# A change to a kernel

A Trainium2 kernel in raw Bass. Each change is traced through the code before it is run; then its result is given, and at the end why.

## The inputs

From the reference program:

~~~python
D_MODEL = 2048
BATCH = 1
SEQ = 512
DEPTH = 1
DEC_BATCH = 8
DEC_SEQ = 4
PAST_LEN = 1024
PAGE_SIZE = 128
HEAD_DIM = 128
N_HEADS = D_MODEL // HEAD_DIM
N_KV_HEADS = N_HEADS // 4
GROUP = N_HEADS // N_KV_HEADS
Q_DIM = N_HEADS * HEAD_DIM
KV_DIM = N_KV_HEADS * HEAD_DIM
QKV_DIM = Q_DIM + 2 * KV_DIM
D_FF = 4 * D_MODEL
N_MIXERS = 2
N_FOX_LAYERS = (DEPTH + 1) // 2
FOX_Q_BLOCK = 128
MOBA_BLOCK = 256
MOBA_TOPK = 3
MOBA_Q_BLOCK = 32
FGATE_BIAS = 3.0
RMS_EPS = 1e-6
F32 = jnp.float32
kernel_name = "fox_moba_hybrid_decode_step"
_drawn_inputs = setup_inputs
def setup_inputs(seed: int = 0) -> dict:
    key = jax.random.key(seed)
    ks = jax.random.split(key, 20)
    n_pages = PAST_LEN // PAGE_SIZE
    n_used = DEC_BATCH * n_pages
    n_pool = n_used + n_used // 4
    nrm = jax.random.normal
    x_prompt = nrm(ks[0], (BATCH, SEQ, D_MODEL), F32)
    x_sample = nrm(ks[1], (DEC_BATCH, DEC_SEQ, D_MODEL), F32)
    cache_k = nrm(ks[2], (DEPTH, n_pool, PAGE_SIZE, N_KV_HEADS, HEAD_DIM), F32)
    cache_v = nrm(ks[3], (DEPTH, n_pool, PAGE_SIZE, N_KV_HEADS, HEAD_DIM), F32)
    cache_logf = jax.nn.log_sigmoid(FGATE_BIAS + nrm(ks[4], (N_FOX_LAYERS, n_pool, PAGE_SIZE, N_HEADS), F32))
    page_table = jax.random.permutation(ks[5], n_pool)[:n_used].reshape(DEC_BATCH, n_pages).astype(jnp.int32)
    attn_norm = 1.0 + 0.02 * nrm(ks[6], (DEPTH, D_MODEL), F32)
    w_qkv = nrm(ks[7], (DEPTH, D_MODEL, QKV_DIM), F32) * D_MODEL ** -0.5
    q_norm = 1.0 + 0.02 * nrm(ks[8], (DEPTH, HEAD_DIM), F32)
    k_norm = 1.0 + 0.02 * nrm(ks[9], (DEPTH, HEAD_DIM), F32)
    w_fgate = nrm(ks[10], (N_FOX_LAYERS, D_MODEL, N_HEADS), F32) * D_MODEL ** -0.5
    b_fgate = FGATE_BIAS + 0.1 * nrm(ks[11], (N_FOX_LAYERS, N_HEADS), F32)
    w_o = nrm(ks[12], (DEPTH, Q_DIM, D_MODEL), F32) * Q_DIM ** -0.5
    mlp_norm = 1.0 + 0.02 * nrm(ks[13], (DEPTH, D_MODEL), F32)
    w_up = nrm(ks[14], (DEPTH, D_MODEL, D_FF), F32) * D_MODEL ** -0.5
    w_down = nrm(ks[15], (DEPTH, D_FF, D_MODEL), F32) * D_FF ** -0.5
    return {"x_prompt": x_prompt, "x_sample": x_sample, "cache_k": cache_k, "cache_v": cache_v,
            "cache_logf": cache_logf, "page_table": page_table, "attn_norm": attn_norm, "w_qkv": w_qkv,
            "q_norm": q_norm, "k_norm": k_norm, "w_fgate": w_fgate, "b_fgate": b_fgate, "w_o": w_o,
            "mlp_norm": mlp_norm, "w_up": w_up, "w_down": w_down}
def setup_inputs(seed=0):
    import zlib
    import numpy as np
    out = dict(_drawn_inputs(seed))
    spreads = {}
    factors = {'attn_norm': 2.779, 'q_norm': 8.0, 'mlp_norm': 3.134}
    for name, (base, spread) in spreads.items():
        noise = np.random.default_rng([zlib.crc32(name.encode()), seed]).standard_normal(out[name].shape)
        drawn = base * np.exp(spread * noise) if base else spread * noise
        out[name] = __import__('jax').numpy.asarray(drawn.astype(out[name].dtype))
    for name, factor in factors.items():
        out[name] = (out[name] * factor).astype(out[name].dtype)
    return out
~~~

## The kernel

This version passes the check below. Parts that the changes do not touch are left out, as marked.

~~~python
from contextlib import ExitStack
import concourse.bass as bass
from concourse import mybir
F32 = mybir.dt.float32
F32R = mybir.dt.float32r
I32 = mybir.dt.int32
ACT = mybir.ActivationFunctionType
ALU = mybir.AluOpType
AX = mybir.AxisListType
P = 128
BIG = 1.0e30
def fox_layer(nc, x_prompt, x_sample, cache_k, cache_v, cache_logf, page_table, attn_norm, w_qkv, q_norm,
# ... lines 13 to 17 left out
    NH = cache_logf.shape[3]
# ... lines 19 to 22 left out
    T = SEQ + NS
    HALF = T // 2
    QT = SEQ // P
    TT = QT + 1
    KC = D // P
    UC = 8
# ... lines 29 to 34 left out
    NU = NH * QT
    NPS = 4
    TURN_LAG, VALUE_LAG = 3, 4
    PAGE_SLOT = [1 + n * 13 // 16 for n in range(NB * NPG)]
    LATE = NU - 2 * QT
# ... lines 40 to 42 left out
    with ExitStack() as ctx:
# ... lines 44 to 68 left out
        tmp_c, tmp_c_at, _ = at("tmp_c", [P, 2, T], F32)
# ... lines 70 to 126 left out
        d_diff, b22_raw = tmp_c[:, 1, 0:HALF], tmp_c[:, 1, HALF:T]
        t1_row, t2_row = tmp_c[:, 0, 0:HALF], tmp_c[:, 0, HALF:T]
# ... lines 129 to 151 left out
        rstd = tmp_c[:, 1, :]
# ... lines 153 to 243 left out
        rstd_ready = sem("rstd_ready")
# ... lines 245 to 309 left out
        s_outT = sem("s_outT")
        s_out = sem("s_out")
        mix_hi = sem("mix_hi")
        mix_lo = sem("mix_lo")
        d_made = sem("d_made")
        b22_scaled = sem("b22_scaled")
        b11_hi_made, b11_lo_made = sem("b11_hi_made"), sem("b11_lo_made")
        t1_hi_made, t1_lo_made = sem("t1_hi_made"), sem("t1_lo_made")
        b21_hi_made, b21_lo_made = sem("b21_hi_made"), sem("b21_lo_made")
        t2_made, t2_hi_made, t2_lo_made = sem("t2_made"), sem("t2_hi_made"), sem("t2_lo_made")
        n4_made, n4_hi_made, n4_lo_made = sem("n4_made"), sem("n4_hi_made"), sem("n4_lo_made")
        b22_hi_made, b22_lo_made = sem("b22_hi_made"), sem("b22_lo_made")
        t3_b22_made, t3_made, t3_hi_made, t3_lo_made = (sem("t3_b22_made"), sem("t3_made"), sem("t3_hi_made"),
                                                        sem("t3_lo_made"))
        quad_loaded = [sem(f"quad_loaded{i}") for i in range(4)]
        a_sum = sem("a_sum")
        a_hi = sem("a_hi")
        a_lo = sem("a_lo")
        a_used = sem("a_used")
        a_copy = sem("a_copy")
        a_add = sem("a_add")
        a_relu = sem("a_relu")
        a_sq = sem("a_sq")
        a_t = sem("a_t")
        u_stored = [sem(f"u_stored{i}") for i in range(7)]
        u_loaded, U_BASE = page_loaded[0:7], 16 * NB
        u_hi_made = sem("u_hi_made")
        u_lo_made = sem("u_lo_made")
        pair_loaded = [sem("pair_loaded0"), sem("pair_loaded1")]
        y_add = sem("y_add")
        y_turned = sem("y_turned")
        y_evac = sem("y_evac")
        y_stored = [sem("y_stored0"), sem("y_stored1")]
        U_K, U_Q, U_V, U_O, U_D = 0, 8, 40, 48, 80
        T_K, T_Q, T_V, T_O = 1, 5, 21, 25
        NQ = DFF // (2 * P)
        LAST = KC - 4
        P1, P2, P5, P4, P6, P3, P7 = range(7)
        QH = 14
        A21, A22, A11, A12 = range(4)
        C11, C12, C22, C21 = range(4)
        X, Z, Y, W = range(4)
        def w_half(w, r):
            return w[:, r // 2, (r % 2) * 4:(r % 2) * 4 + 4]
# ... lines 354 to 359 stand in the diff
        RND = KC // 2
        A_END = QH * NQ
        D1, D7, D6, D2, D5, D4, D3 = range(7)
        ADD_A, ADD_BD, ADD_W, ADD_F, ADD_ZX = range(5)
        U_T1, U_N4, U_B21, U_B22, U_B11, U_T2, U_T3 = range(7)
        PART = [U_B11, U_T3, U_T2, U_B21, U_T1, U_N4, U_B22]
        OPS = [slice(U_B11, U_T3 + 1), slice(U_T1, U_B22 + 1)]
        def part_of(tensors, part):
            return tensors[0][:, part - U_B11] if part >= U_B11 else tensors[1][:, part]
        assert UC == RND and NV == 4 * RND
        def down_sum(n):
            return {D1: w_raw[:, A11], D2: w_raw[:, A12], D4: w_raw[:, A22], D6: s_diff, D3: s_diff}.get(n, s_sum)
        def down_part(n, h):
            return down_sum(n)[:, 4 * h:4 * h + 4, :]
        def down_bank(v, b):
            return ps[:, 3 * (v % 2) + b, 0:HALF]
        def down_rows(v):
            m = 2 * (v % RND)
            return xT[:, m, :], xT[:, m + 1, :]
        def y_place(c):
            return y_last if c == KC - 1 else y_buf[c % 2]
        def down_arrived(v):
            return 16 * (NQ + v + 1 + max(0, v - (NV - UC)))
        def down_sums(v, n):
            return 4 * NQ + 4 * v + n
        def added(v, kind):
            return 5 * v + kind + 1
        def o_acc(m):
            return acc((2, 3, 0, 1)[m - LAST]) if m >= LAST else acc((T_O + m) % 2)
        def o_unit(m, half):
            return U_O + 2 * m + half if m < LAST else U_O + 2 * LAST + 4 * half + m - LAST
        w_f_v = w_fgate[0].rearrange("(k p) n -> p k n", p=P)
        w_qkv_v = w_qkv[0].rearrange("(k p) n -> p k n", p=P)
        w_o_v = w_o[0].rearrange("(k p) n -> p k n", p=P)
        w_up_v = w_up[0].rearrange("(k e p) n -> p e k n", p=P, e=2)
        w_down_v = w_down[0].rearrange("(k e p) n -> p e k n", p=P, e=2)
        kp = cache_k[0].rearrange("n p g d -> n p (g d)")
        vp = cache_v[0].rearrange("n p g d -> n p (g d)")
        def k_slot(p):
            return k_low[:, p, :] if p < 4 else k_high[:, p - 4, :]
        def page_numbers(engine, b):
            return [engine.value_load(pages[0:1, b * NPG + p:b * NPG + p + 1], min_val=0, max_val=NPOOL - 1)
                    for p in range(NPG)]
        block = ctx.enter_context(nc.Block())
        @block.sync
        def _(sp):
# ... lines 406 to 490 left out
            sp.wait_ge(tokc_made, 1)
            sp.dma_start(nf_prompt[0, 0].rearrange("(t p) h -> p t h", p=P), tokc[:, 0:QT, :]).then_inc(lf_stored, 16)
            sp.dma_start(nf_sample[0].rearrange("b i h -> (b i) h"), tokc[0:NS, QT, :]).then_inc(lf_stored, 16)
            for u in range(NU):
                if u >= 2 * QT and u % QT == 0 and u // QT + 1 < NH:
                    load_c_row(u // QT + 1)
                for n in pages_of(u):
                    b, p = n // NPG, n % NPG
                    if p == 0:
                        here = ahead
                        if b + 1 < NB:
                            ahead = page_numbers(sp, b + 1)
                    if n == NPG:
                        sp.wait_ge(kv_stored, 64)
                    load_v_page(b, p, here[p])
                    if b + 1 < NB:
                        load_k_page(b + 1, p, ahead[p])
                    if n == 1:
                        sp.wait_ge(kv_act, 3)
                        sp.wait_ge(kv_dve, 2)
                        sp.dma_start(nv_prompt[0, 0].rearrange("(t p) g d -> p t (g d)", p=P), v_tok[:]).then_inc(kv_stored, 16)
                        sp.dma_start(nv_sample[0].rearrange("b i g d -> (b i) (g d)"), v_new[:]).then_inc(kv_stored, 16)
                    if n == 3:
                        sp.wait_ge(kv_act, 5)
                        sp.wait_ge(kv_dve, 5)
                        sp.dma_start(nk_prompt[0, 0].rearrange("(t p) g d -> p t (g d)", p=P), k_tok[:, 0:QT, :]).then_inc(kv_stored, 16)
                        sp.dma_start(nk_sample[0].rearrange("b i g d -> (b i) (g d)"), k_tok[0:NS, QT, :]).then_inc(kv_stored, 16)
                for b in seq_at(u, 1):
                    if b + 2 < NB:
                        load_c_dec(b + 2)
            sp.wait_ge(pv_done, LATE)
            sp.wait_ge(kv_act, 6)
            def load_o(m, half):
                u = o_unit(m, half)
                load_unit(u // 4, u % 4, cols(w_o_v, half, m * P))
            for m in range(1, LAST):
                for half in range(2):
                    load_o(m, half)
            for half in range(2):
                for m in range(LAST, KC):
                    load_o(m, half)
            def load_factor(q, a):
                if q == 0:
                    sp.wait_ge(w_lo_made, U_D - 4 + (a - U_D) % 4 + 1)
# ... lines 535 to 541 stand in the diff
                sp.wait_ge(a_used, QH * (NQ - 1) + 2 * n + 2)
                part = PART[n]
                sp.wait_ge(u_stored[part], 16 * UC)
                sp.dma_start(part_of(d_raw, part)[:, 1], u_rows[0:UC, :, part, :].rearrange("k p t -> p k t")
                             ).then_inc(u_loaded[n], 16)
            def load_pair(v, late):
                pair = (v - 1 + UC) % NV
                ops = OPS[late]
                sp.wait_ge(a_used, A_END + QH * (v - 1) + (QH if late else 2 * D6 + 2))
                for part in range(ops.start, ops.stop):
                    sp.wait_ge(u_stored[part], 16 * (pair + 1))
                sp.dma_start(d_raw[late][:, :, 1, (v - 1) % UC, :], u_rows[pair, :, ops, :]).then_inc(pair_loaded[late], 16)
            def load_down(v, a):
                if v == 0:
                    if a == A22:
                        sp.wait_ge(a_lo, QH * (NQ - 1) + 2 * P4 + 2)
                    else:
                        sp.wait_ge(a_sum, 4 * (NQ - 1) + (4 if a == A12 else 3))
                elif a == A11:
                    sp.wait_ge(a_lo, A_END + QH * (v - 1) + 2 * D1 + 2)
                    sp.wait_ge(a_sum, down_sums(v - 1, 1))
                elif a == A21:
                    sp.wait_ge(a_sum, down_sums(v - 1, 3))
                elif a == A12:
                    sp.wait_ge(a_sum, down_sums(v - 1, 4))
                    sp.wait_ge(a_lo, A_END + QH * (v - 1) + 2 * D2 + 2)
                else:
                    sp.wait_ge(a_lo, A_END + QH * (v - 1) + 2 * D4 + 2)
                m, e = 2 * (v % RND) + (a in (A21, A22)), int(a in (A12, A22))
                for k0, k1 in ((v, min(v + UC, NV)), (0, v + UC - NV)):
                    if k1 > k0:
                        c0 = (k0 - v) % NV
                        sp.dma_start(w_raw[:, a, c0:c0 + k1 - k0], w_down_v[:, e, k0:k1, m * P:(m + 1) * P]
                                     ).then_inc(quad_loaded[a], 16)
            for a in (A11, A12, A21, A22):
                load_factor(0, a)
            for q in range(NQ - 1):
                for a in (A11, A21, A22, A12):
                    load_factor(q + 1, a)
            load_operand(0)
            load_operand(1)
            load_down(0, A11)
            load_down(0, A21)
            load_operand(2)
            load_down(0, A22)
            load_down(0, A12)
# ... lines 588 to 599 left out
            for v in range(NV):
# ... lines 601 to 603 left out
                if v == 0:
# ... lines 605 to 607 left out
                    load_down(1, A12)
                    load_down(1, A22)
                elif v + 1 < NV:
                    for a in (A11, A21, A12):
# ... lines 612 to 626 left out
        def _(pool):
# ... lines 628 to 680 left out
            def add_squares():
                for c in range(1, KC):
# ... lines 683 to 685 left out
                    nc.gpsimd.tensor_tensor(tmp_c[:, 0, :], tmp_c[:, 0, :], tmp_b[:, c % 2, :], ALU.add
# ... lines 687 to 724 left out
            for u in range(1, NU + 1):
# ... lines 726 to 756 left out
        def _(act):
# ... lines 758 to 797 left out
            def head_root(m):
# ... lines 799 to 801 left out
                nc.scalar.activation(halves(tmp_c[:, 0, :]), acc(2), ACT.Sqrt, bias=eps_t[:], scale=1.0 / HD
# ... lines 803 to 828 left out
                    kq_tile(i, k, U_Q, T_Q, NKV)
            split((U_V + 2) // 4, (U_V + 2) % 4)
            head_root(NKV + NH - 1)
            for u in range(U_V + 3, U_V + 2 * NKV):
                split(u // 4, u % 4)
            def take_kv(n):
                act.wait_ge(kv_turned, n + 1)
                nc.scalar.copy(*kv_move(n)).then_inc(kv_act, 1)
            def exps(u):
                n, t, w = unit_of(u)
                act.wait_ge(biased, u + 1)
                nc.scalar.activation(probs_of(u)[:, 0:w], probs_of(u)[:, 0:w], ACT.Exp, scale=-1.0,
                                     bias=nmax[:, u % NPS:u % NPS + 1], accum_out=rsum[:, u % NPS:u % NPS + 1]
                                     ).then_inc(exp_made, 1)
            def take_pT(u):
                n, t, w = unit_of(u)
                act.wait_ge(p_turned, u + 1)
                if u >= 2:
                    act.wait_ge(pv_done, u - 1)
                nc.scalar.copy(pT_of(u)[:, 0:w], ps[:, PT_BANK, 0:w]).then_inc(pT_made, 1)
            def take_out(h):
                act.wait_ge(pv_done, 2 * h + 2)
                nc.scalar.copy(kq[:, NKV + h // 2, (h % 2) * 2 * P:(h % 2 + 1) * 2 * P], ps[:, OUT_BANK, 0:2 * P]
                               ).then_inc(out_evac, 1)
            def take_kT(n):
                b, p = n // NPG, n % NPG
                act.wait_ge(k_turned, n + 1)
                if p % 4 == 0 and b:
                    act.wait_ge(half_scored, 2 * b + p // 4 - 1)
                nc.scalar.copy(kcT[:, p // 4, :, (p % 4) * P:(p % 4 + 1) * P],
                               ps[:, PAGE_BANK, :].rearrange("p (g n) -> p g n", g=NKV)).then_inc(kcT_act, 1)
            def s_exps(b):
                act.wait_ge(s_logit, 2 * b + 2)
                nc.scalar.activation(sprob[:, 0:PAST + DS], sprob[:, 0:PAST + DS], ACT.Exp, scale=-1.0,
                                     bias=s_nmax[:, b % 2], accum_out=s_rsum[:, b % 2]).then_inc(s_exp, 1)
            def take_spT(b):
                act.wait_ge(s_turned, b + 1)
                nc.scalar.copy(spT[:].rearrange("p n r -> p (n r)"), psf[:, SEQ_BANK * 512:(SEQ_BANK + 2) * 512]
                               ).then_inc(spT_made, 1)
            def mixed_hi(c):
                act.wait_ge(s_out, NB)
                act.wait_ge(out_evac, 2 * c + 2)
                nc.scalar.copy(act_hi[:, c, :], kq[:, NKV + c, :]).then_inc(mix_hi, 1)
            take_kv(0)
# ... lines 873 to 880 stand in the diff
                    take_kv(6 + 2 * u)
                if u == QT + 2:
                    act.wait_ge(kv_dve, 2)
                    act.wait_ge(cdiag_made, 1)
                    nc.scalar.copy(late_v, v_tok[:, :, (NKV - 1) * P:NKV * P]).then_inc(kv_act, 1)
# ... lines 886 to 891 stand in the diff
                    take_spT(b)
                if u >= VALUE_LAG and (u - VALUE_LAG) % 2:
                    take_out((u - VALUE_LAG) // 2)
                for c in range(NH):
                    if MIXED_SLOT[c] == u:
                        mixed_hi(c)
                if u == LATE + VALUE_LAG - 2:
                    act.wait_ge(p_turned, LATE - 2)
                    split(U_O // 4, U_O % 4)
                if u == LATE + VALUE_LAG:
                    act.wait_ge(p_turned, LATE)
                    split((U_O + 1) // 4, (U_O + 1) % 4)
                if u == NU + 1:
                    split((U_O + 2) // 4, (U_O + 2) % 4)
            mixed_hi(NH - 1)
            def o_square(m):
                act.wait_ge(acc_free[(T_O + m) % 2], (T_O + m) // 2 + 1)
                if m >= 3:
                    act.wait_ge(sq_added, m - 2)
                nc.scalar.activation(tmp_c[:, 0, :] if m == 0 else tmp_b[:, m % 2, :], xT[:, m, :], ACT.Square
                                     ).then_inc(sq_made, 1)
            def after_even(p):
                m = 2 * p
                o_square(m)
                if p == 0:
                    act.wait_ge(mix_lo, NH)
                nc.scalar.activation(b11_hi[:, p, :], xT[:, m, 0:HALF], ACT.Identity, scale=g_mlp[:, m:m + 1]
                                     ).then_inc(b11_hi_made, 1)
                act.wait_ge(d_made, p + 1)
                nc.scalar.activation(t1_hi[:, p, :], d_diff, ACT.Identity, scale=g_mlp[:, m:m + 1]
                                     ).then_inc(t1_hi_made, 1)
            def after_odd(p):
                m = 2 * p + 1
                act.wait_ge(acc_free[(T_O + m) % 2], (T_O + m) // 2 + 1)
                nc.scalar.activation(b21_hi[:, p, :], xT[:, m, 0:HALF], ACT.Identity, scale=g_mlp[:, m:m + 1]
                                     ).then_inc(b21_hi_made, 1)
                if p:
                    act.wait_ge(t2_made, p)
                nc.scalar.activation(b22_raw, xT[:, m, HALF:T], ACT.Identity, scale=g_mlp[:, m:m + 1]
                                     ).then_inc(b22_scaled, 1)
                o_square(m)
            def t2_cast(p):
                act.wait_ge(unit_used, U_D - 4)
                act.wait_ge(t2_made, p + 1)
                nc.scalar.copy(t2_hi[:, p, :], t2_raw[:, p, :]).then_inc(t2_hi_made, 1)
            def n4_cast(p):
                act.wait_ge(n4_made, p + 1)
                nc.scalar.copy(n4_hi[:, p, :], n4_raw[:, p, :]).then_inc(n4_hi_made, 1)
            def b22_cast(p):
                m = 2 * p + 1
                nc.scalar.activation(b22_hi[:, p, :], xT[:, m, HALF:T], ACT.Identity, scale=g_mlp[:, m:m + 1]
                                     ).then_inc(b22_hi_made, 1)
            def t3_cast(p):
                act.wait_ge(t3_made, p + 1)
                nc.scalar.copy(t3_hi[:, p, :], t3_raw[:, p, :]).then_inc(t3_hi_made, 1)
            def cast(q, n):
                if QH * q + n < 4:
                    act.wait_ge(unit_used, U_D - 1 + n // 2)
                else:
                    act.wait_ge(a_used, QH * q + n - 3)
                if n == 2 * P1:
                    act.wait_ge(quad_loaded[A11], 16 * (q + 1))
                elif n == 2 * P2:
                    act.wait_ge(quad_loaded[A12], 16 * (q + 1))
                elif n == 2 * P4:
                    act.wait_ge(quad_loaded[A22], 16 * (q + 1))
                elif n == 2 * P5:
                    act.wait_ge(a_sum, 4 * q + 1)
# ... lines 960 to 968 stand in the diff
                act.wait_ge(a_used, QH * q + 2 * done + 2)
                if q:
                    act.wait_ge(a_add, 4 * (q - 1) + freed)
                elif j == 0:
                    act.wait_ge(sq_added, KC - 1)
                nc.scalar.copy(c_buf[:, j], quad_bank(q, Y if j == 1 else X)).then_inc(a_copy, 1)
            def square_u(q, i):
                act.wait_ge(a_relu, 4 * q + i + 1)
                nc.scalar.activation(t_buf[:, i], t_buf[:, i], ACT.Square).then_inc(a_sq, 1)
            for m in range(LAST):
                for u in range(U_O + 2 * m + 2 + (m == 0), U_O + 2 * m + 4):
                    split(u // 4, u % 4)
                (after_odd if m % 2 else after_even)(m // 2)
            for u in range(U_D - 6, U_D - 2):
                split(u // 4, u % 4)
            for p in range(6):
                t2_cast(p)
            for p in range(6):
                n4_cast(p)
            split((U_D - 2) // 4, (U_D - 2) % 4)
            after_even(6)
            split((U_D - 1) // 4, (U_D - 1) % 4)
            after_odd(6)
            t2_cast(6)
            n4_cast(6)
            cast(0, 0)
            cast(0, 1)
            after_even(7)
            cast(0, 2)
            cast(0, 3)
# ... lines 999 to 1006 stand in the diff
            for p in range(4):
                b22_cast(p)
            cast(0, 8)
            cast(0, 9)
            t3_cast(0)
            t3_cast(1)
            take_x(0, 1)
            cast(0, 10)
            cast(0, 11)
            for p in range(4, UC):
                b22_cast(p)
            for p in range(2, UC):
                t3_cast(p)
            cast(0, 12)
            take_x(0, 2)
            cast(0, 13)
            act.wait_ge(ssq_ready, 1)
            nc.scalar.activation(halves(tmp_c[:, 0, :]), acc(2), ACT.Sqrt, bias=eps_t[:], scale=1.0 / D
                                 ).then_inc(std_ready, 1)
            def operand_cast(n, h):
                act.wait_ge(u_loaded[n], U_BASE + 16)
                fac, raw, half = part_of(d_fac, PART[n]), part_of(d_raw, PART[n]), slice(4 * h, 4 * h + 4)
                nc.scalar.copy(fac[:, 0, half, :], raw[:, 1, half, :]).then_inc(u_hi_made, 1)
            def pair_cast(v, late):
                act.wait_ge(pair_loaded[late], 16 * v)
                r = (v - 1) % UC
                nc.scalar.copy(d_fac[late][:, :, 0, r, :], d_raw[late][:, :, 1, r, :]).then_inc(u_hi_made, 1)
            def cast_down(v, n, h):
                g = QH * v + 2 * n + h
                if g < 4:
                    act.wait_ge(a_used, QH * NQ + g - 3)
                else:
                    act.wait_ge(a_used, A_END + g - 3)
                if n == D1:
                    act.wait_ge(quad_loaded[A11], down_arrived(v))
                elif n == D7:
                    act.wait_ge(a_sum, down_sums(v, 1))
                elif n == D6:
                    act.wait_ge(a_sum, down_sums(v, 2))
                elif n == D2:
                    act.wait_ge(quad_loaded[A12], down_arrived(v))
                elif n == D5:
                    act.wait_ge(a_sum, down_sums(v, 3))
                elif n == D4:
                    act.wait_ge(quad_loaded[A22], down_arrived(v))
                else:
                    act.wait_ge(a_sum, down_sums(v, 4))
# ... lines 1054 to 1082 left out
            def take_y(c, n):
                act.wait_ge(y_turned, n + 1)
                if c == KC - 1:
                    act.wait_ge(a_sum, down_sums(NV - 1, 3))
# ... lines 1087 to 1096 left out
            for q in range(1, NQ):
                cast(q, 0)
                cast(q, 1)
                if q > 1:
                    square_u(q - 1, C11)
                cast(q, 2)
                take_x(q - 1, 3)
                for n in range(3, 7):
                    cast(q, n)
                take_x(q, 0)
                cast(q, 7)
# ... lines 1108 to 1111 left out
                cast(q, 8)
                cast(q, 9)
                take_x(q, 1)
                cast(q, 10)
                cast(q, 11)
                if q == NQ - 1:
                    operand_cast(0, 0)
                cast(q, 12)
# ... lines 1120 to 1122 left out
                cast(q, 13)
# ... lines 1124 to 1179 left out
        def _(dve):
# ... lines 1181 to 1192 left out
            def take_scaled(dst, t, u_done, rows=P):
                dve.wait_ge(unit_used, u_done)
                return nc.vector.tensor_tensor(halves(dst), acc(t % 2, rows), halves(rstd[0:rows]), ALU.mult)
# ... lines 1196 to 1220 left out
            nc.vector.reciprocal(x_rstd[:], x_std[:]).then_inc(norm_chain, 1)
# ... lines 1222 to 1229 left out
            nc.vector.tensor_copy(rstd, psf[:, 2048:2048 + T]).then_inc(norm_chain, 1)
# ... lines 1231 to 1233 left out
            nc.vector.tensor_tensor(halves(fz[:, 0, :]), ps[0:NH, 6:8, 0:HALF], halves(rstd[0:NH]), ALU.mult
# ... lines 1235 to 1279 left out
            def norm_head(m, s):
# ... lines 1281 to 1283 left out
                nc.vector.reciprocal(tmp_c[:, 0, :], tmp_c[:, 0, :]).then_inc(head_rec, 1)
# ... lines 1285 to 1287 left out
                nc.vector.scalar_tensor_tensor(out=dst, in0=tmp_a[:, s, :], scalar=gain, in1=tmp_c[:, 0, :],
# ... lines 1289 to 1358 left out
            def invert(u):
                dve.wait_ge(exp_made, u + 1)
                nc.vector.reciprocal(rinv[:, u % NPS:u % NPS + 1], rsum[:, u % NPS:u % NPS + 1]).then_inc(rinv_made, 1)
# ... lines 1362 to 1379 left out
            def s_spread(b):
# ... lines 1381 to 1385 left out
                nc.vector.reciprocal(s_rinv[:, b % 2], s_rsum[:, b % 2])
# ... lines 1387 to 1405 left out
            for u in range(NU + VALUE_LAG):
# ... lines 1407 to 1412 left out
                if u < NU:
# ... lines 1414 to 1421 left out
                if u < NU:
# ... lines 1423 to 1435 left out
                if u == NU + 1:
# ... lines 1437 to 1480 left out
            def b22_rest(p):
                m = 2 * p + 1
                dve.wait_ge(b22_hi_made, p + 1)
                nc.vector.scalar_tensor_tensor(out=b22_lo[:, p, :], in0=xT[:, m, HALF:T], scalar=g_mlp[:, m:m + 1],
                                               in1=b22_hi[:, p, :], op0=ALU.mult, op1=ALU.subtract
                                               ).then_inc(b22_lo_made, 1)
# ... lines 1487 to 1491 left out
            def rest(q, n):
                dve.wait_ge(a_hi, QH * q + n + 1)
                r = (QH * q + n) % 4
                nc.vector.tensor_tensor(w_half(w_lo, r), factor(n), w_half(w_hi, r), ALU.subtract).then_inc(a_lo, 1)
            def rests(q, unit):
                rest(q, 2 * unit)
                rest(q, 2 * unit + 1)
            def sum1(q):
                if q:
                    dve.wait_ge(a_lo, QH * (q - 1) + 2 * P3 + 2)
                dve.wait_ge(quad_loaded[A21], 16 * (q + 1))
                dve.wait_ge(quad_loaded[A22], 16 * (q + 1))
                nc.vector.tensor_tensor(s_sum[:], w_raw[:, A21], w_raw[:, A22], ALU.add).then_inc(a_sum, 1)
            def sum2(q):
                dve.wait_ge(a_lo, QH * q + 2 * P5 + 2)
                nc.vector.tensor_tensor(s_sum[:], w_raw[:, A11], s_sum[:], ALU.subtract).then_inc(a_sum, 1)
            def sum3(q):
                if q:
                    dve.wait_ge(a_lo, QH * q)
                nc.vector.tensor_tensor(s_diff[:], w_raw[:, A21], w_raw[:, A11], ALU.subtract).then_inc(a_sum, 1)
            def sum4(q):
                dve.wait_ge(a_lo, QH * q + 2 * P6 + 2)
                nc.vector.tensor_tensor(s_sum[:], w_raw[:, A12], s_sum[:], ALU.add).then_inc(a_sum, 1)
            def add(q, i):
                x_or_y, bank, used, copied = ((0, Z, P2, 1), (2, Y, P3, 3), (3, None, None, 4), (3, W, P4, 4))[i]
                dve.wait_ge(a_copy, 4 * q + copied)
                if used is not None:
                    dve.wait_ge(a_used, QH * q + 2 * used + 2)
                if q:
                    dve.wait_ge(a_t, 4 * q)
                    dve.wait_ge(u_stored[(U_B11, U_T3, U_B22, U_B21)[i]], 16 * q)
                nc.vector.tensor_tensor(t_buf[:, i], c_buf[:, 1] if bank is None else quad_bank(q, bank),
                                        c_buf[:, x_or_y], ALU.add).then_inc(a_add, 1)
            def relu(q, i):
                dve.wait_ge(a_add, 4 * q + i + 1)
                t0 = HALF * (i in (C12, C22))
                nc.vector.scalar_tensor_tensor(out=t_buf[:, i], in0=t_buf[:, i], scalar=0.0, in1=rstd[:, t0:t0 + HALF],
                                               op0=ALU.max, op1=ALU.mult).then_inc(a_relu, 1)
            for m in range(LAST):
                for u in range(U_O + 2 * m + 2 + (m == 0), U_O + 2 * m + 4):
                    split(u // 4, u % 4)
                if m % 2:
                    o_add(m)
                    b21_rest(m // 2)
                else:
                    after_even(m // 2)
            for u in range(U_D - 6, U_D - 2):
                split(u // 4, u % 4)
            for p in range(6):
                t2_rest(p)
                n4_sum(p)
            for p in range(6):
                n4_rest(p)
            split((U_D - 2) // 4, (U_D - 2) % 4)
            after_even(6)
            split((U_D - 1) // 4, (U_D - 1) % 4)
            o_add(KC - 3)
            b21_rest(6)
            t2_rest(6)
            n4_sum(6)
            n4_rest(6)
            rests(0, P1)
# ... lines 1554 to 1588 stand in the diff
                dve.wait_ge(a_sq, 4 * q + 4)
                if q:
                    dve.wait_ge(u_stored[U_T1], 16 * q)
                nc.vector.tensor_tensor(t1_row, t_buf[:, C12], t_buf[:, C11], ALU.subtract).then_inc(a_t, 1)
                dve.wait_ge(a_t, 4 * q + 1)
                if q:
                    dve.wait_ge(u_stored[U_T2], 16 * q)
                nc.vector.tensor_tensor(t2_row, t_buf[:, C22], t1_row, ALU.subtract).then_inc(a_t, 1)
                nc.vector.tensor_tensor(t_buf[:, C12], t_buf[:, C12], t_buf[:, C22], ALU.subtract).then_inc(a_t, 1)
                dve.wait_ge(a_t, 4 * q + 3)
                if q:
                    dve.wait_ge(u_stored[U_N4], 16 * q)
                nc.vector.tensor_tensor(n4_row[:], t_buf[:, C21], t2_row, ALU.subtract).then_inc(a_t, 1)
            def operand_rest(n, h):
                dve.wait_ge(u_hi_made, 2 * n + h + 1)
                fac, raw, half = part_of(d_fac, PART[n]), part_of(d_raw, PART[n]), slice(4 * h, 4 * h + 4)
                nc.vector.tensor_tensor(fac[:, 1, half, :], raw[:, 1, half, :], fac[:, 0, half, :], ALU.subtract
                                        ).then_inc(u_lo_made, 1)
            def pair_rest(v, late):
                dve.wait_ge(u_hi_made, 14 + 2 * (v - 1) + late + 1)
                r = (v - 1) % UC
                nc.vector.tensor_tensor(d_fac[late][:, :, 1, r, :], d_raw[late][:, :, 1, r, :], d_fac[late][:, :, 0, r, :],
                                        ALU.subtract).then_inc(u_lo_made, 1)
            def rest_down(v, n, hs=(0, 1)):
                for h in hs:
                    g = QH * v + 2 * n + h
                    dve.wait_ge(a_hi, A_END + g + 1)
                    nc.vector.tensor_tensor(w_half(w_lo, g % 4), down_part(n, h), w_half(w_hi, g % 4), ALU.subtract
                                            ).then_inc(a_lo, 1)
            def down_s3(v):
                if v:
                    dve.wait_ge(a_lo, A_END + QH * (v - 1) + 2 * D5 + 2)
                else:
                    dve.wait_ge(a_lo, QH * (NQ - 1) + 2 * P3 + 2)
                dve.wait_ge(quad_loaded[A21], down_arrived(v))
                dve.wait_ge(quad_loaded[A11], down_arrived(v))
                nc.vector.tensor_tensor(s_sum[:], w_raw[:, A21], w_raw[:, A11], ALU.subtract).then_inc(a_sum, 1)
            def down_s2(v):
                if v:
                    dve.wait_ge(a_lo, A_END + QH * v)
                else:
                    dve.wait_ge(a_lo, QH * NQ)
                dve.wait_ge(quad_loaded[A22], down_arrived(v))
                dve.wait_ge(a_sum, down_sums(v, 1))
                nc.vector.tensor_tensor(s_diff[:], s_sum[:], w_raw[:, A22], ALU.add).then_inc(a_sum, 1)
            def down_s1(v):
                dve.wait_ge(a_lo, A_END + QH * v + 2 * D7 + 2)
                dve.wait_ge(a_sum, down_sums(v, 2))
                nc.vector.tensor_tensor(s_sum[:], w_raw[:, A21], w_raw[:, A22], ALU.add).then_inc(a_sum, 1)
            def down_s4(v):
                dve.wait_ge(a_lo, A_END + QH * v + 2 * D6 + 2)
                dve.wait_ge(quad_loaded[A12], down_arrived(v))
                nc.vector.tensor_tensor(s_diff[:], w_raw[:, A12], s_diff[:], ALU.subtract).then_inc(a_sum, 1)
            def take_a(v):
                row1, _ = down_rows(v)
                dve.wait_ge(a_copy, 4 * NQ + 4 * v + 1)
                nc.vector.tensor_tensor(row1[:, 0:HALF], row1[:, 0:HALF], c_buf[:, 0], ALU.add).then_inc(y_add, 1)
            def take_bd(v):
                _, row2 = down_rows(v)
                dve.wait_ge(a_copy, 4 * NQ + 4 * v + 4)
                nc.vector.tensor_tensor(halves(row2), halves(row2), c_buf[:, 2:4], ALU.add).then_inc(y_add, 1)
            def take_zx(v):
                row1, _ = down_rows(v)
                if v == NV - 1:
                    dve.wait_ge(y_add, added(v, ADD_A))
                    nc.vector.tensor_tensor(row1[:, 0:HALF], row1[:, 0:HALF], down_bank(v, 0), ALU.add)
                    dve.wait_ge(a_used, A_END + QH * (v + 1))
                    nc.vector.tensor_tensor(row1[:, HALF:T], row1[:, HALF:T], down_bank(v, 1), ALU.add).then_inc(y_add, 1)
                    return
                dve.wait_ge(a_used, A_END + QH * (v + 1))
                dve.wait_ge(y_add, added(v, ADD_A))
                k = 3 * (v % 2)
                nc.vector.tensor_tensor(halves(row1), halves(row1), ps[:, k:k + 2, 0:HALF], ALU.add).then_inc(y_add, 1)
            def take_wf(v):
                _, row2 = down_rows(v)
                dve.wait_ge(y_add, added(v, ADD_BD))
                dve.wait_ge(a_used, A_END + QH * v + 2 * D4 + 2)
                nc.vector.tensor_tensor(row2[:, 0:HALF], row2[:, 0:HALF], down_bank(v, 2), ALU.add).then_inc(y_add, 1)
                nc.vector.tensor_tensor(row2[:, HALF:T], row2[:, HALF:T], c_buf[:, 1], ALU.add).then_inc(y_add, 1)
            for q in range(1, NQ):
                if q > 1:
                    rests(q, P1)
                    sum1(q)
                    rests(q, P2)
# ... lines 1673 to 1678 stand in the diff
                sum2(q)
                rest(q, 2 * P4 + 1)
                sum3(q)
                rests(q, P6)
                sum4(q)
                if q < NQ - 1:
                    rests(q, P3)
                    input_sums(q - 1)
                    rests(q, P7)
                    add(q, C11)
                    relu(q, C11)
            input_sums(NQ - 2)
            rests(NQ - 1, P3)
            rest(NQ - 1, 2 * P7)
            operand_rest(0, 0)
            rest(NQ - 1, 2 * P7 + 1)
            operand_rest(0, 1)
            add(NQ - 1, C11)
            rest_down(0, D1, (0,))
            down_s3(0)
            rest_down(0, D1, (1,))
            operand_rest(1, 0)
            operand_rest(1, 1)
            rest_down(0, D7)
            down_s2(0)
            operand_rest(2, 0)
            operand_rest(2, 1)
            rest_down(0, D6)
            for i in (C12, C22, C21):
                add(NQ - 1, i)
            operand_rest(3, 0)
            operand_rest(3, 1)
            rest_down(0, D2)
            down_s1(0)
            operand_rest(4, 0)
            operand_rest(4, 1)
            rest_down(0, D5)
            take_a(0)
            operand_rest(5, 0)
            operand_rest(5, 1)
            rest_down(0, D4)
            down_s4(0)
            operand_rest(6, 0)
            operand_rest(6, 1)
# ... lines 1723 to 1754 left out
        def _(pe):
# ... lines 1756 to 2017 left out
            for u in range(NU + VALUE_LAG):
                if u < NU:
# ... lines 2020 to 2029 left out
                if u >= TURN_LAG and u - TURN_LAG < NU:
                    turn_probs(u - TURN_LAG)
# ... lines 2032 to 2040 left out
            def last_chunks(c):
                if c == UC // 2:
                    for n in range(KC):
                        if MIXED_SLOT[n] + 1 >= NU + VALUE_LAG:
# ... lines 2045 to 2073 left out
            def quad(i, k, first=False):
# ... lines 2075 to 2085 left out
                product(i, k, P5, Y, t1_hi, t1_lo, True, t1_lo_made if first else None)
                if first:
                    pe.wait_ge(sq_added, KC - 1)
                    column_sums(tmp_c[:, 0, :], acc(2), ssq_ready)
# ... lines 2090 to 2093 left out
                product(i, k, P3, Y, b22_hi, b22_lo, False, b22_lo_made if first else None)
# ... lines 2095 to 2176 left out
~~~

## The check

Each version is built for the chip and then run in the instruction-level simulator with its race detector on. The run must end, and the outputs must be finite and agree with the reference within bounds. A version can fail by a data race, a semaphore race, a deadlock, NaN or inf, wrong values, a read of memory that it has not written, or a refusal by the build. The simulator fills memory that was never written with NaN and refuses most reads of bytes that still belong to an earlier tile.

## Change 1, to the kernel above

~~~diff
--- before.py
+++ after.py
@@ -354,6 +354,8 @@
         def factor(n):
             src = {P1: w_raw[:, A11], P2: w_raw[:, A12], P4: w_raw[:, A22], P7: s_diff}.get(n // 2, s_sum)
             return src[:, (n % 2) * 4:(n % 2) * 4 + 4, :]
+        def sum_at(q, n):
+            return 4 * q + ((1, 2, 4, 3) if q == 0 else (1, 2, 3, 4))[n - 1]
         def quad_bank(q, b):
             return ps[:, 4 * (q % 2) + b, 0:HALF]
         NV = DFF // P // 2
@@ -535,7 +537,7 @@
                 elif a == A22:
                     sp.wait_ge(a_lo, QH * (q - 1) + 2 * P4 + 2)
                 else:
-                    sp.wait_ge(a_sum, 4 * (q - 1) + (4 if a == A12 else 3))
+                    sp.wait_ge(a_sum, sum_at(q - 1, 4 if a == A12 else 3))
                 m, e = 2 * q + (a in (A21, A22)), a in (A12, A22)
                 sp.dma_start(w_raw[:, a], w_up_v[:, int(e), :, m * P:(m + 1) * P]).then_inc(quad_loaded[a], 16)
             def load_operand(n):
@@ -873,8 +875,6 @@
             take_kv(2)
             take_kv(4)
             for u in range(NU + VALUE_LAG):
-                if u >= TURN_LAG and u - TURN_LAG < NU:
-                    take_pT(u - TURN_LAG)
                 if u < NU:
                     exps(u)
                 if u < 2:
@@ -886,6 +886,8 @@
                 for n in pages_of(u):
                     if n % 2 == 0:
                         take_kT(n)
+                if u >= TURN_LAG and u - TURN_LAG < NU:
+                    take_pT(u - TURN_LAG)
                 for b in seq_at(u, 2):
                     s_exps(b)
                 for b in seq_at(u, 3):
@@ -960,9 +962,9 @@
                 elif n == 2 * P6:
                     act.wait_ge(a_sum, 4 * q + 2)
                 elif n == 2 * P7:
-                    act.wait_ge(a_sum, 4 * q + 3)
+                    act.wait_ge(a_sum, sum_at(q, 3))
                 elif n == 2 * P3:
-                    act.wait_ge(a_sum, 4 * q + 4)
+                    act.wait_ge(a_sum, sum_at(q, 4))
                 nc.scalar.copy(w_half(w_hi, (QH * q + n) % 4), factor(n)).then_inc(a_hi, 1)
             def take_x(q, j):
                 done, freed = ((P1, 1), (P5, 3), (P6, 2), (P7, 4))[j]
@@ -999,8 +1001,8 @@
             after_odd(7)
             cast(0, 4)
             t2_cast(7)
+            cast(0, 5)
             n4_cast(7)
-            cast(0, 5)
             cast(0, 6)
             take_x(0, 0)
             cast(0, 7)
@@ -1554,35 +1556,38 @@
             after_even(7)
             o_add(KC - 1)
             rests(0, P2)
+            sum1(0)
             b21_rest(7)
-            sum1(0)
+            rest(0, 2 * P5)
             t2_rest(7)
             n4_sum(7)
-            rests(0, P5)
+            rest(0, 2 * P5 + 1)
             n4_rest(7)
             rests(0, P4)
             sum2(0)
             t3_diff(0)
             t3_diff(1)
             rests(0, P6)
+            sum4(0)
             for p in range(4):
                 b22_rest(p)
-            sum3(0)
-            sum4(0)
+            rests(0, P3)
             for p in range(2, 5):
                 t3_diff(p)
-            rests(0, P3)
+            for p in range(4, 6):
+                b22_rest(p)
+            sum3(0)
+            for p in range(6, UC):
+                b22_rest(p)
             for p in range(5, UC):
                 t3_diff(p)
-            for p in range(4, UC):
-                b22_rest(p)
             add(0, C11)
             rests(0, P7)
             rests(1, P1)
             sum1(1)
             rests(1, P2)
             dve.wait_ge(std_ready, 1)
-            nc.vector.reciprocal(rstd, tmp_c[:, 0, :]).then_inc(rstd_ready, 1)
+            nc.vector.reciprocal(rstd[:, 0:HALF], tmp_c[:, 0, 0:HALF]).then_inc(rstd_ready, 1)
             dve.wait_ge(rstd_ready, 1)
             relu(0, C11)
             def input_sums(q):
@@ -1673,6 +1678,9 @@
                 for i in (C12, C22, C21):
                     add(q - 1, i)
                 rests(q, P5)
+                if q == 1:
+                    nc.vector.reciprocal(rstd[:, HALF:T], tmp_c[:, 0, HALF:T]).then_inc(rstd_ready, 1)
+                    dve.wait_ge(rstd_ready, 2)
                 for i in (C12, C22, C21):
                     relu(q - 1, i)
                 rest(q, 2 * P4)
~~~

### Trace

1. Hunks in order.
 - `sum_at(q, n)` is new: it gives 1, 2, 4, 3 for q = 0 and `4*q + n` otherwise.
 - `load_factor` (sync) waits on `a_sum` through `sum_at`.
 - ScalarE: `take_pT(u - TURN_LAG)` moves behind `exps(u)`, the `take_kv`/`late_v` lines and `take_kT`. It touches PT_BANK, `pT_of`, `pT_made`.
 - `cast`: the P7 and P3 waits use `sum_at`.
 - ScalarE: `cast(0, 5)` moves ahead of `n4_cast(7)`.
 - VectorE: the q = 0 order changes for `sum1`, `sum3`, `sum4`, the P5 and P3 rests, `b22_rest`, `t3_diff`. It touches `s_sum`, `s_diff`, `a_sum`, `a_lo`.
 - The reciprocal is split in halves: `rstd_ready` reaches 1, then 2 in trip q = 1, over `tmp_c[:, 0]` and `tmp_c[:, 1]`.

2. Values of `a_sum`. The new VectorE order for q = 0 is sum1, sum2, sum4, sum3, so the counts are sum1 = 1, sum2 = 2, sum4 = 3, sum3 = 4. `sum_at(0, 4)` = 3 and `sum_at(0, 3)` = 4, which match. For q = 1 the loop runs sum3 before sum4: 4+3 = 7 and 4+4 = 8, which match. At q = 31 the values are 127 and 128. `load_down(0, ...)` keeps `4*(NQ-1) + 4` and `+ 3` with NQ = 32, where the usual order holds. P5 and P6 casts wait for 1 and 2, unchanged.

3. Can the loads for q = 1 overwrite operands still being read?
 - A11 and A21 wait for `a_sum` 4, that is sum3(0), the last reader of both. sum2 (A11) and sum1 (A21) come earlier on the queue.
 - A12 waits for 3, that is sum4(0), its last reader. The P2 rests on A12 come earlier on VectorE, and each waited for its cast.
 - A22 waits for `a_lo` 8; sum1(0) and the P4 rests are then done.
 No overwrite.

4. Does `s_sum` survive until its readers finish? The order is P1=0, P2=1, P5=2, P4=3, P6=4, P3=5, P7=6. sum2(0) waits for `a_lo` 6, so both P5 rests and their casts are over. sum4(0) waits for `a_lo` 10, and `rests(0, P6)` stands before it; casts 8 and 9 precede those rests. P3 reads sum4's result after `a_sum` 3. sum1(1) waits for `a_lo` 12, both P3 rests. `s_diff` is written by sum3(0) at count 4, read by casts 12 and 13 behind `a_sum` 4, and rewritten by sum3(1) behind `a_lo` 14. All closed by these waits.

5. Is there a cycle in the start of q = 0? ScalarE runs cast 3, `after_odd(7)`, cast 4, `t2_cast(7)`, cast 5, `n4_cast(7)`, cast 6, `take_x(0,0)`, cast 7. VectorE runs rests P2, sum1, `b21_rest(7)`, rest 4, `t2_rest(7)`, `n4_sum(7)`, rest 5, `n4_rest(7)`, rests P4.
 - sum1(0) needs A21 and A22 loaded. Those wait for `w_lo_made` 79 and 80, produced by `split(U_D - 1)` and earlier, long before.
 - `b21_rest(7)` needs `after_odd(7)`, which needs `acc_free` (from the o_add line ahead) and `t2_made` 7.
 - rest 4 needs cast 4: `a_used` 1 and `a_sum` 1. The P1 rests and `after_even(7)` are ahead.
 - rest 5 needs cast 5: `a_used` 2, the end of P1, and `t2_cast(7)`. Nothing there waits on `n4_made`.
 - `n4_cast(7)` needs `n4_sum(7)`, ahead of rest 5.
 - cast 7 needs `a_used` 4, P2 with `b21_lo` 8, made by `b21_rest(7)` ahead.
 The makers of `t2_made` are left out, but no visible edge returns.

6. The second part. VectorE runs P6 rests, sum4, `b22_rest` 0..3, P3 rests, `t3_diff` 2..4, `b22_rest` 4,5, sum3, `b22_rest` 6,7, `t3_diff` 5..7, `add`, P7 rests. ScalarE runs b22 casts 0..3, casts 8, 9, `t3_cast` 0,1, `take_x(0,1)`, casts 10, 11, b22 casts 4..7, t3 casts 2..7, cast 12.
 - Casts 10 and 11 need `a_used` 7 and 8, the P4 halves, whose n4 remainders are finished; and `a_sum` 3, finished.
 - `b22_rest(4)` needs `b22_cast(4)`, which follows cast 11 with no wait of its own.
 - `t3_cast(7)` needs `t3_made` 8, from `t3_diff(7)`, which stands before the P7 rests and depends on none of them.
 - Cast 12 needs `a_used` 9 and `a_sum` 4; casts 13 and (1,0) need 10 and 11. P6 and P3's first half need t2 and `b22_lo`, both issued earlier.
 No cycle. The 4-slot ring of `w_hi`/`w_lo` is kept by `a_used >= n - 3` and the `a_hi` wait, whatever the rests' position.

7. Reciprocal halves. Does anything read `rstd[:, HALF:T]` before it is made? `relu(0, C11)` has t0 = 0 and reads `rstd[:, 0:HALF]`, guarded by `rstd_ready` 1. C12 (1) and C22 (2) use t0 = HALF; they run in trip q = 1 right after the second reciprocal and `wait_ge(rstd_ready, 2)`. C21 (3) uses the first half.
 Is the source intact? `t2_row` is `tmp_c[:, 0, HALF:T]`, first written in `input_sums(0)`, which the q = 1 trip reaches after sum4(1) and P3, past the reciprocal. ScalarE's Sqrt was covered by `std_ready` 1 on the same VectorE queue. `b22_raw` shares rstd's second half, but its last write is `after_odd(7)`; writing it later only widens the gap. Operands are SBUF fp32 with equal shapes, legal for VectorE.

8. `take_pT`. At trip u it handles unit u-3. Does anything before it in the trip depend on it? The value product lags by 4, so PE trip u needs pT of u-4, copied in ScalarE trip u-1. `turn_probs(u-3)` reuses PT_BANK after the copy of u-4, again from trip u-1. Trip 3: exps(3), then take_pT(0). Trip 20: pT(17) after exps(20); its own wait is `pv_done` 16, unit 15, which PE reaches in trip 19. Final trips with u >= NU skip exps and copy as before. `take_kT` waits on `k_turned` and `half_scored`, fed by PE work that needs only pT(u-4). At u = 6 the `late_v` copy now precedes take_pT(3), waiting on `kv_dve` 2 and `cdiag_made`; their makers are in left-out lines. PE's own wait for PT_BANK is also left out, so an order inferred through `exp_made` cannot be inspected; the printed `pT_made` count per unit is unchanged.

9. Weighing. The sum counts, buffer reuse and the half reciprocals close on printed waits; the startup order rests partly on left-out lines. The riskiest new access is the read of `tmp_c[:, 0, HALF:T]` one trip later, closed by `input_sums(0)` standing after it and by `rstd_ready` 2 before the relus. The residual risk is the hidden PE loop around `take_pT`. The forecast is that the version passes.

Verdict before the run: it passes the check (chance of passing: 85 in 100).

### Result

The version passed the check. It also gave the right result on a Trainium2 chip.

## Why change 1 passed

A near version deadlocked:

~~~text
DeadlockException: Deadlock detected!
simulate(): machine quiescent with 16 timeline(s) still parked — deadlock:
  core 0 I-1431: parked on SemWait { wait: SyncWait { sync_type: semaphore, id: 228, ant_name: Some("a_sum"), wait_mode: sem_ge_imm, wait_value: Some(3), wait_reg: None }, receive_overhead_ns: 0 }
  core 0 I-18368: parked on SemWait { wait: SyncWait { sync_type: semaphore, id: 230, ant_name: Some("a_lo"), wait_mode: sem_ge_imm, wait_value: Some(6), wait_reg: None }, receive_overhead_ns: 12 }
[cut]
~~~

From that version to this one:

~~~diff
--- before.py
+++ after.py
@@ -355,4 +355,6 @@
             src = {P1: w_raw[:, A11], P2: w_raw[:, A12], P4: w_raw[:, A22], P7: s_diff}.get(n // 2, s_sum)
             return src[:, (n % 2) * 4:(n % 2) * 4 + 4, :]
+        def sum_at(q, n):
+            return 4 * q + ((1, 2, 4, 3) if q == 0 else (1, 2, 3, 4))[n - 1]
         def quad_bank(q, b):
             return ps[:, 4 * (q % 2) + b, 0:HALF]
@@ -536,5 +538,5 @@
                     sp.wait_ge(a_lo, QH * (q - 1) + 2 * P4 + 2)
                 else:
-                    sp.wait_ge(a_sum, 4 * (q - 1) + (4 if a == A12 else 3))
+                    sp.wait_ge(a_sum, sum_at(q - 1, 4 if a == A12 else 3))
                 m, e = 2 * q + (a in (A21, A22)), a in (A12, A22)
                 sp.dma_start(w_raw[:, a], w_up_v[:, int(e), :, m * P:(m + 1) * P]).then_inc(quad_loaded[a], 16)
@@ -961,7 +963,7 @@
                     act.wait_ge(a_sum, 4 * q + 2)
                 elif n == 2 * P7:
-                    act.wait_ge(a_sum, 4 * q + 3)
+                    act.wait_ge(a_sum, sum_at(q, 3))
                 elif n == 2 * P3:
-                    act.wait_ge(a_sum, 4 * q + 4)
+                    act.wait_ge(a_sum, sum_at(q, 4))
                 nc.scalar.copy(w_half(w_hi, (QH * q + n) % 4), factor(n)).then_inc(a_hi, 1)
             def take_x(q, j):
@@ -1000,6 +1002,6 @@
             cast(0, 4)
             t2_cast(7)
+            cast(0, 5)
             n4_cast(7)
-            cast(0, 5)
             cast(0, 6)
             take_x(0, 0)
@@ -1559,6 +1561,6 @@
             rest(0, 2 * P5)
             t2_rest(7)
+            n4_sum(7)
             rest(0, 2 * P5 + 1)
-            n4_sum(7)
             n4_rest(7)
             rests(0, P4)
~~~

The tightest place is the q = 0 hand-over between ScalarE and VectorE. `cast(0, 5)` now stands before `n4_cast(7)`, and `n4_sum(7)` before `rest(0, 2 * P5 + 1)`. That rest waits for `a_hi` 6, which is `cast(0, 5)`, and nothing ahead of that cast waits for the eighth `n4_made`.

In the near version both pairs were reversed. `n4_cast(7)` waited for `n4_made` 8, `n4_sum(7)` stood behind the rest, the rest waited for `a_hi` 6, and `cast(0, 5)` stood behind `n4_cast(7)`: a cycle. The sixth `a_lo` is that rest, so `a_lo` 6 stays unmet (likely the tensor engine waiting, since VectorE stops earlier). `a_sum` stays at 1, so the old load of A11 for q = 1 is likely the one parked at 3.

A second cycle lay behind it, not run by itself: `cast(0, 10)` waited for `a_sum` 4, but sum3(0), the fourth, stood after `rests(0, P3)`. Its load wait of 3 would also have let A11 and A21 be overwritten before sum3(0) read them. `sum_at` gives 3 for sum4(0) and 4 for sum3(0), which closes both. The rule, that in-order engine queues must not wait on each other in a circle, comes from the code and the message.

The trace in hindsight. The forecast was right. Step 5 decided it, with "n4_cast(7) needs `n4_sum(7)`, ahead of rest 5"; step 2 settled the `a_sum` counts.

One false count, in step 5: "A21 and A22 loaded. Those wait for `w_lo_made` 79 and 80". With A21 = 0, A22 = 1 and U_D = 80 their own waits are 77 and 78; 79 and 80 belong to A11 and A12, issued before them on sync, so the finding stands.

Step 5's "P2 with `b21_lo` 8", step 6's operands for P4 and P6, and step 8's "needs only pT(u-4)" rested on left-out tensor-engine lines; for P3 the call with `b22_lo` is printed, but not how its waits count. The pass settles that these orders do not deadlock in the simulator, and the chip run gave right results.

To carry over. When work is reordered on two in-order engines that feed each other, follow each moved cast and rest pair through both queues for a circle. When increments of one shared semaphore swap places, renumber every wait on it that is meant for one of them, the loads that reuse the buffers included.
